# A change to a kernel

A Trainium2 kernel in raw Bass. Each change is traced through the code before it is run; then its result is given, and at the end why.

## The inputs

From the reference program:

~~~python
D_MODEL = 1024
BATCH = 1
SEQ = 512
DEPTH = 2
N_MIXERS = 2
N_SSD_LAYERS = (DEPTH + 1) // 2
N_ATTN_LAYERS = DEPTH // 2
SSD_EXPAND = 2
SSD_D_INNER = SSD_EXPAND * D_MODEL
SSD_HEADDIM = 64
SSD_HEADS = SSD_D_INNER // SSD_HEADDIM
SSD_D_STATE = 128
SSD_GROUPS = 8
SSD_HPG = SSD_HEADS // SSD_GROUPS
SSD_CONV = 5
SSD_CHUNK = 128
SSD_GN = SSD_GROUPS * SSD_D_STATE
SSD_CONV_DIM = SSD_D_INNER + 2 * SSD_GN
SSD_IN_DIM = SSD_D_INNER + SSD_CONV_DIM + 2 * SSD_HEADS
ATTN_HEADS = 8
ATTN_HEAD_DIM = 64
ATTN_V_HEAD = 2 * ATTN_HEAD_DIM
ATTN_QK_DIM = ATTN_HEADS * 2 * ATTN_HEAD_DIM
ATTN_V_DIM = ATTN_HEADS * ATTN_V_HEAD
ATTN_IN_DIM = 2 * ATTN_QK_DIM + 2 * ATTN_V_DIM
Q_BLOCK = 128
REL_BUCKETS = 32
REL_MAX_DIST = 128
RMS_EPS = 1e-6
kernel_name = "bidir_hybrid_ssd_diffattn_trunk"
_drawn_inputs = setup_inputs
def setup_inputs(seed: int = 0) -> dict:
    key = jax.random.key(seed)
    ks = jax.random.split(key, 20)
    f32 = jnp.float32
    nrm = lambda k, shape, scale: jax.random.normal(k, shape, f32) * scale
    NS, NA = N_SSD_LAYERS, N_ATTN_LAYERS
    x = jax.random.normal(ks[0], (BATCH, SEQ, D_MODEL), f32)
    norm_w = 1.0 + nrm(ks[1], (DEPTH, D_MODEL), 0.1)
    ssd_w_in = nrm(ks[2], (NS, D_MODEL, SSD_IN_DIM), D_MODEL ** -0.5)
    ssd_conv_w = nrm(ks[3], (NS, SSD_CONV, SSD_CONV_DIM), SSD_CONV ** -0.5)
    ssd_conv_b = nrm(ks[4], (NS, SSD_CONV_DIM), 0.02)
    dt0 = jnp.exp(jax.random.uniform(ks[5], (NS, 2, SSD_HEADS), f32)
                  * (math.log(0.1) - math.log(0.001)) + math.log(0.001))
    ssd_dt_bias = dt0 + jnp.log(-jnp.expm1(-dt0))
    ssd_a_log = jnp.log(jax.random.uniform(ks[6], (NS, 2, SSD_HEADS), f32, 1.0, 16.0))
    ssd_d = 1.0 + nrm(ks[7], (NS, SSD_HEADS), 0.1)
    ssd_norm_w = 1.0 + nrm(ks[8], (NS, SSD_D_INNER), 0.1)
    ssd_w_out = nrm(ks[9], (NS, SSD_D_INNER, D_MODEL), SSD_D_INNER ** -0.5)
    attn_w_in = nrm(ks[10], (NA, D_MODEL, ATTN_IN_DIM), D_MODEL ** -0.5)
    attn_q_norm = 1.0 + nrm(ks[11], (NA, ATTN_HEAD_DIM), 0.1)
    attn_k_norm = 1.0 + nrm(ks[12], (NA, ATTN_HEAD_DIM), 0.1)
    attn_lambda = nrm(ks[13], (NA, 4, ATTN_HEAD_DIM), 0.1)
    attn_subln = 1.0 + nrm(ks[14], (NA, ATTN_V_HEAD), 0.1)
    attn_w_out = nrm(ks[15], (NA, ATTN_V_DIM, D_MODEL), ATTN_V_DIM ** -0.5)
    rel_bias = nrm(ks[16], (REL_BUCKETS, ATTN_HEADS), 0.5)
    return {"x": x, "norm_w": norm_w,
            "ssd_w_in": ssd_w_in, "ssd_conv_w": ssd_conv_w, "ssd_conv_b": ssd_conv_b,
            "ssd_dt_bias": ssd_dt_bias, "ssd_a_log": ssd_a_log, "ssd_d": ssd_d,
            "ssd_norm_w": ssd_norm_w, "ssd_w_out": ssd_w_out,
            "attn_w_in": attn_w_in, "attn_q_norm": attn_q_norm, "attn_k_norm": attn_k_norm,
            "attn_lambda": attn_lambda, "attn_subln": attn_subln, "attn_w_out": attn_w_out,
            "rel_bias": rel_bias}
def setup_inputs(seed=0):
    import zlib
    import numpy as np
    out = dict(_drawn_inputs(seed))
    spreads = {}
    factors = {'attn_q_norm': 3.129, 'attn_k_norm': 3.475, 'attn_lambda': 8.0}
    for name, (base, spread) in spreads.items():
        noise = np.random.default_rng([zlib.crc32(name.encode()), seed]).standard_normal(out[name].shape)
        drawn = base * np.exp(spread * noise) if base else spread * noise
        out[name] = __import__('jax').numpy.asarray(drawn.astype(out[name].dtype))
    for name, factor in factors.items():
        out[name] = (out[name] * factor).astype(out[name].dtype)
    return out
~~~

## The kernel

This version passes the check below. Parts that the changes do not touch are left out, as marked.

~~~python
import math
from contextlib import ExitStack
from typing import NamedTuple
import numpy as np
import concourse.bass as bass
from concourse import mybir
F32 = mybir.dt.float32
F32R = mybir.dt.float32r
ALU = mybir.AluOpType
ACT = mybir.ActivationFunctionType
AXX = mybir.AxisListType.X
ds = bass.ds
P = 128
L = 512
NC = L // P
D = 1024
KT = D // P
EPS = 1e-6
RING = 4
AHEAD = 3
HEADS, HD, N = 32, 64, 128
GROUPS = 8
HPG = HEADS // GROUPS
# ... lines 24 to 26 left out
TAPS = 5
CT = (DI + 2 * GROUPS * N) // P
# ... lines 29 to 31 left out
UNITS_O1 = 2 * (DI // (2 * P))
AH = 8
SEG = 128
UPH = KT // 2
U_O1 = UNITS_SSD
U_AT = U_O1 + UNITS_O1
# ... lines 38 to 44 stand in the diff
SUM0 = 80
PC_W, PC_B, PC_NS, PC_N0, PC_N1, PC_D = 0, TAPS * CT, TAPS * CT + CT, TAPS * CT + CT + GT, \
    TAPS * CT + CT + GT + KT, TAPS * CT + CT + GT + 2 * KT
PC_END = PC_D + GT
class Unit(NamedTuple):
    m: object
    per: int
    c: int
    def plus(self, n):
        return Unit(self.m, self.per, self.c + n)
# ... lines 55 to 66 left out
def head_unit(m, half, p):
    return Unit(m, 2 * UPH, U_AT + UPH * (2 + half) + p)
def fixed(u):
    return Unit(0, RING, u)
# ... lines 71 to 79 left out
def build(nc, x, norm_w, ssd_w_in, ssd_conv_w, ssd_conv_b, ssd_dt_bias, ssd_a_log, ssd_d,
# ... lines 81 to 83 left out
    with stack:
        def sb(name, shape, dt=F32, where=stack):
            return where.enter_context(nc.sbuf_tensor(name, shape, dt))
        def sem(name):
            return stack.enter_context(nc.semaphore(name))
# ... lines 89 to 94 left out
        ident = sb("ident", [P, P])
        upto = sb("upto", [P, P])
        from_ = sb("from_", [P, P])
        ones = sb("ones", [P, P])
# ... lines 99 to 127 left out
        oT_hi = sb("oT_hi", [P, AH, L], F32R, att)
        oT_lo = sb("oT_lo", [P, AH, L], F32R, att)
        h = sb("h", [P, NC, D], F32, att)
        qkvz = sb("qkvz", [P, NC, 4 * SEG], F32, att)
        qk_sq = sb("qk_sq", [P, NC, 2 * SEG], F32, att)
        qT_hi = sb("qT_hi", [P, 2, L], F32R, att)
        qT_lo = sb("qT_lo", [P, 2, L], F32R, att)
        v_hi = sb("v_hi", [P, 2, NC, SEG], F32R, att)
        v_lo = sb("v_lo", [P, 2, NC, SEG], F32R, att)
        gate = sb("gate", [P, 2, NC, SEG], F32, att)
        ztan = sb("ztan", [P, NC, SEG], F32, att)
# ... lines 139 to 144 left out
        o_nat = sb("o_nat", [P, NC, SEG], F32, att)
        o_sq = sb("o_sq", [P, NC, SEG], F32, att)
        chan = sb("chan", [P, 4], F32, att)
        lamv = sb("lamv", [P, 4, HD], F32, att)
        stat = sb("stat", [P, 96], F32, att)
        part3 = sb("part3", [P, L], F32, att)
        att.close()
        out_sb = h
        partial = (qk_sq[:, 0:2, :].rearrange("p c n -> p (c n)"), qk_sq[:, 2:4, :].rearrange("p c n -> p (c n)"),
                   wbias[:, 0, 0:L], part3[:, :])
        bank = [stack.enter_context(nc.psum_tensor(f"bank{i}", [P, L], F32)) for i in range(8)]
# ... lines 156 to 172 left out
        hi_done, lo_done, unit_done = sem("hi_done"), sem("lo_done"), sem("unit_done")
        evac, conv_done, tan_done, silu_done = sem("evac"), sem("conv_done"), sem("tan_done"), sem("silu_done")
        tr_done, x_nat_in, rows_in, mask_done, exp_done, m_done = (
            sem("tr_done"), sem("x_nat_in"), sem("rows_in"), sem("mask_done"), sem("exp_done"), sem("m_done"))
        xdec_done, st_done, prev0_in, prev_done, diag_done, off_done = (
            sem("xdec_done"), sem("st_done"), sem("prev0_in"), sem("prev_done"), sem("diag_done"), sem("off_done"))
        sum_done, erows_sb, erows_out, edec_in, off_used, g_done, sq_in, sq_done = (
            sem("sum_done"), sem("erows_sb"), sem("erows_out"), sem("edec_in"), sem("off_used"), sem("g_done"), sem("sq_in"),
            sem("sq_done"))
        gs_hi, gs_done, ssq_mm, ssq_sb, rstdy, xres_in, h_half = (
            sem("gs_hi"), sem("gs_done"), sem("ssq_mm"), sem("ssq_sb"), sem("rstdy"), sem("xres_in"), sem("h_half"))
        att_in, att_consts = sem("att_in"), sem("att_consts")
        h_ss, h_ms, h_rstd, hT_done, hT_hi, hT_lo = (
            sem("h_ss"), sem("h_ms"), sem("h_rstd"), sem("hT_done"), sem("hT_hi"), sem("hT_lo"))
        bias_in = [sem(f"bias_in{i}") for i in range(2)]
        qkvz_in, qk_sqd, qk_ms, qk_rs, qk_ready, tqk_done, qk_hi, qk_lo = (
            sem("qkvz_in"), sem("qk_sqd"), sem("qk_ms"), sem("qk_rs"), sem("qk_ready"), sem("tqk_done"),
            sem("qk_hi"), sem("qk_lo"))
        v_hi_done, v_lo_done, ztan_done, gate_done = (
            sem("v_hi_done"), sem("v_lo_done"), sem("ztan_done"), sem("gate_done"))
        s_done, smax, e_done, a_done, t_done, at_hi, at_lo, pv_done = (
            sem("s_done"), sem("smax"), sem("e_done"), sem("a_done"), sem("t_done"), sem("at_hi"),
            sem("at_lo"), sem("pv_done"))
        o_copied, o_back = sem("o_copied"), sem("o_back")
        o_sqd, o_ms, o_rs, og_done, ot_done, ot_hi, ot_lo = (
# ... lines 198 to 204 stand in the diff
                self.eng, self.s, self.n, self.off = eng, s, 0, 0
            def __call__(self, ins):
                self.n += 1
                ins.then_inc(self.s, 1)
                self.eng.wait_ge(self.s, self.off + self.n)
# ... lines 210 to 227 left out
        cw = ssd_conv_w[0].rearrange("k (t c) -> (k t) c", c=P)
        par_rows = ((stage[:, 0:P], cw[0:P, :]),
                    (stage[0:32, P:2 * P], cw[P:P + 32, :]),
                    (stage[32:64, P:2 * P], ssd_conv_b.rearrange("a (t c) -> (a t) c", c=P)),
                    (stage[64:80, P:2 * P], ssd_norm_w.rearrange("a (t c) -> (a t) c", c=P)),
# ... lines 233 to 238 stand in the diff
        a_part = bank[4][:, NC * 2 * HEADS:NC * 2 * HEADS + 2 * HEADS]
        f_rows = bias_fill[:, 0:2 * L]
        relb = bias_fill[:, 2 * L:2 * L + BUCKETS]
        def f32(ap):
            return ap.bitcast(F32)
        def flat(t):
            return t[:, :, :, :].rearrange("p c d n -> p (c d n)")
        def flat3(t):
            return (t if isinstance(t, bass.AP) else t[:, :, :]).rearrange("p c n -> p (c n)")
# ... lines 248 to 277 left out
        def _(sp):
# ... lines 279 to 323 left out
            def load_bias(m, half):
                after(sp, smax, m * (2 * NC) + (half - 1) * NC)
                src = bass.AP(tensor=bias_rows.tensor, offset=m * (4 * L) + half * 2 * L, ap=[[1, P], [1, BW]])
                sp.dma_start(wbias[:, half, :], src).then_inc(bias_in[half], 16)
            def head_loads(m, half):
                if not (isinstance(m, int) and m < 0):
                    load_bias(m, half)
                for p in range(UPH):
                    u = head_unit(m, half, p)
                    free_raw(u)
                    for kk in range(2):
                        sp.dma_start(w_raw_2[u.slot][:, kk, :].rearrange("p (s n) -> p s n", s=4),
                                     awin[:, 2 * p + kk, :, ds((m * 2 + 2 + half) * SEG, SEG)])\
# ... lines 337 to 339 left out
            sp.wait_ge(bias_out, 16)
            head_loads(0, 0)
            head_loads(0, 1)
            with sp.Fori(1, 3) as m:
                head_loads(m, 0)
                head_loads(m, 1)
            for n in range(UPH * 2):
# ... lines 347 to 355 stand in the diff
        @block.gpsimd
        def _(pool):
            own = Own(pool, own_p)
            for dst, src in par_rows[3:]:
                pool.dma_start(dst, src).then_inc(par_in_p, 16)
            nc.gpsimd.memset(expo[:, :], -0.5)
            nc.gpsimd.memset(ones[:, :], 1.0)
            nc.gpsimd.memset(upto[:, :], 1.0)
            nc.gpsimd.memset(from_[:, :], 1.0)
            own(nc.gpsimd.memset(ident[:, :], 0.0))
            nc.gpsimd.affine_select(out=ident[:, :], in_=ident[:, :], compare_op=ALU.not_equal, fill=1.0,
# ... lines 367 to 379 left out
            def power(dst, src, n):
                return nc.gpsimd.tensor_tensor(dst, src, expo[:, 0:n], ALU.pow)
# ... lines 382 to 384 left out
            def split_lo(u):
                s = u.slot
                pool.wait_ge(hi_done, u.u + 1)
                nc.gpsimd.tensor_tensor(w_lo[:, s, :], w_raw[:, s, :], f32(w_hi[:, s, :]), ALU.subtract)\
                    .then_inc(lo_done, 1)
# ... lines 390 to 445 left out
            for n in range(UNITS_O1):
# ... lines 447 to 449 left out
                if n == 6:
                    squares(GROUPS - 1)
                    pool.wait_ge(ssq_sb, 1)
                    power(small[:, 16:20], small[:, 12:16], NC).then_inc(rstdy, 1)
            pool.wait_ge(h_ms, 1)
            power(small[:, 36:40], small[:, 32:36], NC).then_inc(h_rstd, 1)
            def head_norm_squares(a):
                pool.wait_ge(qkvz_in, a * NC + NC)
                nc.gpsimd.tensor_tensor(qk_sq[:, :, :], qkvz[:, :, 0:2 * SEG], qkvz[:, :, 0:2 * SEG],
                                        ALU.mult).then_inc(qk_sqd, 1)
            def stage_ops(m, half, s, has):
                it = m * 2 + 2 + half
                if s == 1:
                    if has(1):
                        pool.wait_ge(qk_ms, it)
                        power(stat[:, 16:32], stat[:, 0:16], 4 * NC).then_inc(qk_rs, 1)
                par_ = (half + 1) % 2
                if s == 3 and has(3):
                    pool.wait_ge(o_ms, it - 2)
                    power(stat[:, 52:56], stat[:, 48:52], NC).then_inc(o_rs, 1)
                if s == 2:
                    if has(1):
# ... lines 472 to 503 stand in the diff
            def split_hi(u):
                s = u.slot
                act.wait_ge(raw_in[s], u.loaded)
                after(act, unit_done, u.plus(1 - RING).u)
                if isinstance(u.m, int) and u.u == 3:
                    act.wait_ge(dt_mm, 1)
                nc.scalar.copy(w_hi[:, s, :], w_raw[:, s, :]).then_inc(hi_done, 1)
# ... lines 511 to 523 left out
            nc.scalar.copy(dtw_two[:, :, 0, :], dtw_raw).then_inc(dtw_hi, 1)
# ... lines 525 to 528 left out
            for k in range(KT):
                act.wait_ge(hn_t, k + 1)
                nc.scalar.activation(hn_hi[:, k, :], bank[k][:, :], ACT.Copy,
                                     scale=par[:, PC_N0 + k:PC_N0 + k + 1]).then_inc(hn_hi_done, 1)
# ... lines 533 to 541 left out
            def evacuate(m, half, slot):
# ... lines 543 to 552 left out
                nc.scalar.activation(c_acc[:, p, :], b[:, :], ACT.Identity,
                                     bias=par[:, ds(t + PC_B, 1)],
                                     scale=par[:, ds(t + (PC_W + TAPS // 2 * CT), 1)]).then_inc(evac, 1)
# ... lines 556 to 595 left out
            def exps(g, r):
                if isinstance(g, int) and g == 0:
                    act.wait_ge(mask_first, r + 1)
                else:
                    act.wait_ge(mask_done, (g - 1) * HPG + r + 1)
                if r < 2:
                    after(act, g_done, g * 2 - 1 + r)
                else:
                    act.wait_ge(sum_done, g * HPG + r - 1)
                for d in range(2):
                    for c in range(NC):
                        part = rows[:, d * HPG + r, c * P:(c + 1) * P]
                        dst = bank[6 + r % 2][:, c * P:(c + 1) * P] if d else part
                        ins = nc.scalar.activation(dst, part, ACT.Exp, bias=da[:, c, d, ds(g * HPG + r, 1)])
                ins.then_inc(exp_done, 1)
            def next_hi(k):
                act.wait_ge(hT_done, k + 1)
                nc.scalar.activation(hn_hi[:, k, :], bank[k][:, :], ACT.Copy,
                                     scale=par[:, PC_N1 + k:PC_N1 + k + 1]).then_inc(hT_hi, 1)
            def gated_hi(t):
# ... lines 616 to 620 left out
                nc.scalar.activation(dst, gT[:, t, :], ACT.Copy,
                                     scale=par[:, PC_NS + t:PC_NS + t + 1]).then_inc(gs_hi, 1)
# ... lines 623 to 694 left out
            for i in range(2 * NC):
                act.wait_ge(h_half, i + 1)
                hf, c = divmod(i, NC)
# ... lines 698 to 704 left out
            nc.scalar.activation(stat[:, 60:62], stat[:, 60:62], ACT.Exp).then_inc(sp_a, 1)
            act.wait_ge(h_rstd, 1)
            def exps(hd, q, par_):
                act.wait_ge(smax, hd * NC + q + 1)
                after(act, a_done, hd * NC + q)
                for j in range(2):
                    total = SUM0 + par_ * NC + q if j == 0 else 41
                    nc.scalar.activation(ex[:, j, :], sbias[:, j, :], ACT.Exp, bias=stat[:, 36 + j:37 + j],
                                         accum_out=stat[:, total:total + 1]).then_inc(e_done, 1)
            def probs_hi(hd, q):
                act.wait_ge(t_done, hd * NC + q + 1)
# ... lines 716 to 725 stand in the diff
                if s == 0 and has(3):
                    act.wait_ge(pv_done, it - 2)
                    after(act, og_done, it - 3)
                    nc.scalar.copy(o_chan[:, :], bank[7][:, :]).then_inc(o_copied, 1)
                if s == 1 and has(2):
                    probs_hi(it - 2, 1)
                    exps(it - 2, 2, two)
                if s == 2:
                    if has(1):
                        act.wait_ge(qkvz_in, it * NC)
                        after(act, pv_done, it - 2)
                        nc.scalar.copy(v_hi[:, one, :, :], qkvz[:, :, 2 * SEG:3 * SEG]).then_inc(v_hi_done, 1)
                        after(act, gate_done, it - 1)
                        nc.scalar.activation(ztan[:, :, :], qkvz[:, :, 3 * SEG:4 * SEG], ACT.Tanh, scale=0.5)\
                            .then_inc(ztan_done, 1)
                    if has(3):
                        act.wait_ge(o_back, it - 2)
                        nc.scalar.activation(o_chan[:, :], bank[7][:, :], ACT.Square).then_inc(o_sqd, 1)
# ... lines 744 to 746 left out
                if s == 4 and has(1):
                    for j in range(2):
                        act.wait_ge(tqk_done, (it - 1) * 2 + j + 1)
                        after(act, s_done, (it - 1) * 2 * NC)
                        if j == 0:
                            nc.scalar.activation(qT_hi[:, 0, :], bank[4][:, :], ACT.Copy, scale=chan[:, 3:4])\
                                .then_inc(qk_hi, 1)
                        else:
                            nc.scalar.copy(qT_hi[:, 1, :], bank[5][:, :]).then_inc(qk_hi, 1)
                if s == 5:
                    if has(3):
                        act.wait_ge(ot_done, it - 2)
                        nc.scalar.activation(oT_hi_flat[:, ds((it - 3) * L, L)], bank[7][:, :], ACT.Copy,
                                             scale=chan[:, 2:3]).then_inc(ot_hi, 1)
                    if has(2):
# ... lines 762 to 769 stand in the diff
                        after(act, tqk_done, it * 2)
                        after(act, v_lo_done, it)
                        after(act, gate_done, it)
                        for c in range(NC):
                            nc.scalar.activation(qkvz[:, c, :], bank[c][:, :], ACT.Copy,
                                                 scale=small[:, 36 + c:37 + c]).then_inc(qkvz_in, 1)
                    if has(1):
                        exps(it - 1, 1, one)
                        probs_hi(it - 1, 0)
            def head_iteration(m, half, it=None):
                def has(back):
# ... lines 781 to 798 stand in the diff
            V = nc.vector
            def mean_square(c):
                dve.wait_ge(ss_done, c + 1)
                V.tensor_scalar(small[:, 4 + c:5 + c], small[:, c:c + 1], 1.0 / D, EPS, ALU.mult, ALU.add)\
                    .then_inc(ms_done, 1)
            def normalise(c):
                dve.wait_ge(rstd_done, c + 1)
                w = D if c < NC - 1 else 512
                V.tensor_scalar(xs[:, c, 0:w], xs[:, c, 0:w], small[:, 8 + c:9 + c], None, ALU.mult)\
# ... lines 808 to 863 left out
            def silu(m, half, slot):
                u = ssd_unit(m, half, slot)
                par_ = (1 + half) % 2
# ... lines 867 to 1048 left out
            def biased(hd, q, par_):
                w = wbias[:, par_, :]
                w = bass.AP(tensor=w.tensor, offset=w.offset + L - 1 + q * P, ap=[w.ap[0], [-1, L]])
                after(dve, e_done, (hd * NC + q) * 2)
                dve.wait_ge(s_done, (hd * NC + q) * 2 + 2)
                V.memset(stat[:, 34:35], 0.0)
                for j in range(2):
                    ins = V.tensor_tensor_reduce(
                        out=sbias[:, j, :], in0=bank[4 + j][:, :], in1=w, scale=1.0,
                        scalar=-3.0e38, op0=ALU.add, op1=ALU.max, accum_out=stat[:, 32 + j:33 + j])
                own(ins)
                V.tensor_scalar(stat[:, 36:38], stat[:, 32:34], -1.0, None, ALU.mult).then_inc(smax, 1)
            def combine(hd, q, par_):
                dve.wait_ge(e_done, (hd * NC + q) * 2 + 2)
                after(dve, t_done, hd * NC + q - 1)
                total = stat[:, SUM0 + par_ * NC + q:SUM0 + par_ * NC + q + 1]
                own(V.reciprocal(stat[:, 45:46], stat[:, 41:42]))
                own(V.tensor_scalar(stat[:, 46:47], stat[:, 45:46], total, neg_lam, ALU.mult, ALU.mult))
                V.scalar_tensor_tensor(am[:, q % 2, :], ex[:, 1, :], stat[:, 46:47], ex[:, 0, :],
                                       ALU.mult, ALU.add).then_inc(a_done, 1)
            def probs_lo(hd, q):
                dve.wait_ge(at_hi, hd * NC + q + 1)
                V.tensor_tensor(aT_lo[:, :, q * P:(q + 1) * P], by_block(bank[6]),
                                f32(aT_hi[:, :, q * P:(q + 1) * P]), ALU.subtract).then_inc(at_lo, 1)
            def stage_ops(m, half, s, has):
                it = m * 2 + 2 + half
                one, two = (half + 1) % 2, half
                if s == 0 and has(1):
                    dve.wait_ge(qk_sqd, it)
                    own(V.reduce_sum(stat[:, 64:80], qk_sq[:, :, :].rearrange("p c (s n) -> p (c s) n", n=HD),
                                     axis=AXX))
# ... lines 1080 to 1084 left out
                if s == 2:
                    if has(1):
                        qk = qkvz[:, :, 0:2 * SEG].rearrange("p c (s n) -> p c s n", n=HD)
# ... lines 1088 to 1093 left out
                if s == 3:
# ... lines 1095 to 1097 left out
                    if has(3):
                        total = stat[:, SUM0 + one * NC:SUM0 + (one + 1) * NC]
# ... lines 1100 to 1134 left out
                if s == 6 and has(1):
                    dve.wait_ge(ztan_done, it)
                    V.scalar_tensor_tensor(gate[:, one, :, :], ztan[:, :, :], 1.0, qkvz[:, :, 3 * SEG:4 * SEG],
                                           ALU.add, ALU.mult).then_inc(gate_done, 1)
# ... lines 1139 to 1143 left out
            def head_iteration(m, half, it=None):
                def has(back):
                    return it is None or 0 <= it - back < AH
                for s in range(8):
                    if s == 4 and has(1):
                        dve.wait_ge(bias_in[(half + 1) % 2], (m + 1) * 16 + 16 * half)
                    stage_ops(m, half, s, has)
            for it in range(4):
                head_iteration(it // 2 - 1, it % 2, it)
            OWN_H = 2 * (4 * (1 + 2) + 2)
            with dve.Fori(1, 3) as m:
                own.enter(m - 1, OWN_H)
# ... lines 1156 to 1170 stand in the diff
            passes = ((0, 0), (0, 1), (1, 0))
            def product(dst, a, b, first, last):
                for n, (i, j) in enumerate(passes):
                    ins = T.matmul(dst, a[i], b[j], start=first and n == 0, stop=last and n == 2)
                return ins
# ... lines 1176 to 1186 left out
            T.transpose(bank[7][:, P:P + 112], stage[0:112, P:2 * P], ident[0:112, 0:112]).then_inc(par_t, 1)
# ... lines 1188 to 1310 left out
            def next_t(k):
                for c in range(NC):
                    ins = T.transpose(bank[k][:, c * P:(c + 1) * P], h[:, c, k * P:(k + 1) * P], ident[:, :])
                ins.then_inc(hT_done, 1)
# ... lines 1315 to 1347 left out
            def head_unit_part(u, it_free, p, kk):
                if kk == 0:
                    pe.wait_ge(lo_done, u.u + 1)
                k = 2 * p + kk
                w = tuple(t[:, u.slot, kk * 512:kk * 512 + 512] for t in (w_hi, w_lo))
                for c in range(NC):
                    if k == 0:
                        after(pe, qkvz_in, it_free + c + 1)
                    ins = product(bank[c][:, :], col(hn, k, c), w, k == 0, k == KT - 1)
                if kk == 1:
                    ins.then_inc(unit_done, 1)
            def scores(hd, q):
                pe.wait_ge(qk_lo, hd * 2 + 2)
                after(pe, smax, hd * NC + q)
                for j in range(2):
                    rs = slice(j * HD, (j + 1) * HD)
                    a = (qT_hi[rs, 0, q * P:(q + 1) * P], qT_lo[rs, 0, q * P:(q + 1) * P])
                    product(bank[4 + j][:, :], a, (qT_hi[rs, 1, :], qT_lo[rs, 1, :]), True, True)\
                        .then_inc(s_done, 1)
            def probs_t(hd, q):
                pe.wait_ge(a_done, hd * NC + q + 1)
                after(pe, at_lo, hd * NC + q)
                for c in range(NC):
                    ins = T.transpose(bank[6][:, c * P:(c + 1) * P], am[:, q % 2, c * P:(c + 1) * P], ident[:, :])
                ins.then_inc(t_done, 1)
            def values(hd, par_):
                pe.wait_ge(at_lo, hd * NC + NC)
                pe.wait_ge(v_lo_done, hd + 1)
                after(pe, ot_lo, hd)
                for c in range(NC):
                    ins = product(bank[7][:, :], (v_hi[:, par_, c, :], v_lo[:, par_, c, :]),
                                  (aT_hi[:, c, :], aT_lo[:, c, :]), c == 0, c == NC - 1)
                ins.then_inc(pv_done, 1)
            def o_natural(hd):
                pe.wait_ge(o_copied, hd + 1)
                for c in range(NC):
                    ins = T.transpose(bank[7][:, c * P:(c + 1) * P], o_chan[:, c * P:(c + 1) * P], ident[:, :])
                ins.then_inc(o_back, 1)
            def o_channels(hd):
                pe.wait_ge(og_done, hd + 1)
                for c in range(NC):
                    ins = T.transpose(bank[7][:, c * P:(c + 1) * P], o_nat[:, c, :], ident[:, :])
                ins.then_inc(ot_done, 1)
            def qk_channels(hd):
                pe.wait_ge(qk_ready, hd + 1)
                after(pe, smax, hd * NC)
                for j in range(2):
                    for c in range(NC):
                        ins = T.transpose(bank[4 + j][:, c * P:(c + 1) * P],
                                          qkvz[:, c, j * SEG:(j + 1) * SEG], ident[:, :])
                    ins.then_inc(tqk_done, 1)
            def stage_ops(m, half, s, has):
# ... lines 1400 to 1419 left out
                if s == 7:
                    if has(1):
                        scores(it - 1, 1)
                    if has(2):
                        values(it - 2, half)
                    if has(1):
                        probs_t(it - 1, 0)
            def out2(n, kk, rows_, done=None):
                hf, kp = O2_UNITS[n]
                u = fixed(U_O2 + n)
                k = 2 * kp + kk
# ... lines 1431 to 1510 stand in the diff
def kernel(**inputs):
    import numpy as _np
    import concourse.bacc as _bacc
    from concourse import mybir as _mybir
    from concourse.bass_utils import run_bass_kernel_spmd as _run
    nc = _bacc.Bacc("TRN2", target_bir_lowering=False, num_devices=1)
# ... lines 1517 to 1525 left out
~~~

## The check

Each version is built for the chip and then run in the instruction-level simulator with its race detector on. The run must end, and the outputs must be finite and agree with the reference within bounds. A version can fail by a data race, a semaphore race, a deadlock, NaN or inf, wrong values, a read of memory that it has not written, or a refusal by the build. The simulator fills memory that was never written with NaN and refuses most reads of bytes that still belong to an earlier tile.

## Change 1, to the kernel above

~~~diff
--- before.py
+++ after.py
@@ -38,7 +38,6 @@
 U_O2 = U_AT + AH * UPH
 U_END = U_O2 + 2 * (AH // 2)
 O2_UNITS = ((0, 0), (0, 1), (0, 2), (1, 0), (1, 1), (1, 2), (0, 3), (1, 3))
-O2_SPLITS = {(AH, 0): 3, (AH, 2): 4, (AH, 4): 5, (AH + 1, 0): 6, (AH + 1, 2): 7}
 LAM_INIT = 0.8 - 0.6 * math.exp(-0.3 * 1)
 BUCKETS, MAX_DIST = 32, 128
 BW = 2 * L - P
@@ -198,7 +197,9 @@
             sem("o_sqd"), sem("o_ms"), sem("o_rs"), sem("og_done"), sem("ot_done"),
             sem("ot_hi"), sem("ot_lo"))
         out_mm, res_done, out_done = sem("out_mm"), sem("res_done"), sem("out_done")
-        part_in, part_done = sem("part_in"), sem("part_done")
+        part_mm, part_in, part_done = sem("part_mm"), sem("part_in"), sem("part_done")
+        gate_t, gate_in, u_done, osq_mm, hf1_mm, hf1_in, k6_mm = (
+            sem("gate_t"), sem("gate_in"), sem("u_done"), sem("osq_mm"), sem("hf1_mm"), sem("hf1_in"), sem("k6_mm"))
         own_v, own_a, own_p = sem("own_v"), sem("own_a"), sem("own_p")
         class Own:
             def __init__(self, eng, s):
@@ -233,6 +234,8 @@
                     (stage[80:96, P:2 * P], norm_w.rearrange("a (t c) -> (a t) c", c=P)),
                     (stage[96:112, 2 * P:2 * P + 2], ssd_d.rearrange("a (t c) -> (a t) c", c=2)))
         o_chan = o_sq[:, :, :].rearrange("p c n -> p (c n)")
+        u_last = o_nat[:, :, :].rearrange("p c n -> p (c n)")
+        gate_ch = ztan[:, :, :].rearrange("p c n -> p (c n)")
         dtw_two = w_hi[:, 3, :].rearrange("p (k t n) -> p k t n", k=KT, t=2)
         dtw_raw = w_raw[:, 3, 0:KT * 2 * HEADS].rearrange("p (k n) -> p k n", k=KT)
         ln_part = bank[4][:, 0:NC * 2 * HEADS]
@@ -347,9 +350,9 @@
                 if n % UPH == 0:
                     load_bias(3, n // UPH)
                 out_load(fixed(U_O2 + n), awout, *O2_UNITS[n])
-            for hf in range(2):
+            for hf in (1, 0):
                 for c in range(NC):
-                    sp.wait_ge(res_done, hf * NC + c + 1)
+                    sp.wait_ge(res_done, (1 - hf) * NC + c + 1)
                     sp.dma_start(out_rows[:, c, hf * 512:hf * 512 + 512],
                                  out_sb[:, c, hf * 512:hf * 512 + 512]).then_inc(out_done, 16)
             sp.wait_ge(out_done, 16 * 2 * NC)
@@ -472,32 +475,45 @@
                         pool.wait_ge(v_hi_done, it)
                         nc.gpsimd.tensor_tensor(v_lo[:, par_, :, :], qkvz[:, :, 2 * SEG:3 * SEG],
                                                 f32(v_hi[:, par_, :, :]), ALU.subtract).then_inc(v_lo_done, 1)
-            def add_partial():
-                for c in range(NC):
-                    pool.wait_ge(part_in, c + 1)
-                    part = out_sb[:, c, 0:512]
-                    nc.gpsimd.tensor_tensor(part, part, partial[c], ALU.add).then_inc(part_done, 1)
             def head_iteration(m, half, it=None):
                 def has(back):
                     return it is None or 0 <= it - back < AH
                 for s in range(8):
-                    if it == AH + 2 and s == 0:
-                        add_partial()
                     if s == 0 and has(1):
                         head_norm_squares(m * 2 + 1 + half)
                     if s % 2 == 0:
-                        if it is None or it < AH:
-                            split_lo(head_unit(m, half, s // 2).plus(AHEAD))
-                        elif (it, s) in O2_SPLITS:
-                            split_lo(fixed(U_O2 + O2_SPLITS[it, s]))
+                        split_lo(head_unit(m, half, s // 2).plus(AHEAD))
                     stage_ops(m, half, s, has)
             for it in range(4):
                 head_iteration(it // 2 - 1, it % 2, it)
             with pool.Fori(1, 3) as m:
                 head_iteration(m, 0)
                 head_iteration(m, 1)
-            for it in range(AH, AH + 3):
-                head_iteration(it // 2 - 1, it % 2, it)
+            split_lo(fixed(U_O2 + 3))
+            head_norm_squares(AH - 1)
+            pool.wait_ge(qk_ms, AH)
+            power(stat[:, 16:32], stat[:, 0:16], 4 * NC).then_inc(qk_rs, 1)
+            pool.wait_ge(v_hi_done, AH)
+            nc.gpsimd.tensor_tensor(v_lo[:, 1, :, :], qkvz[:, :, 2 * SEG:3 * SEG], f32(v_hi[:, 1, :, :]),
+                                    ALU.subtract).then_inc(v_lo_done, 1)
+            def o_power(hd):
+                pool.wait_ge(o_ms, hd + 1)
+                power(stat[:, 52:56], stat[:, 48:52], NC).then_inc(o_rs, 1)
+            def add_partial(n):
+                for c in range(NC):
+                    pool.wait_ge(part_in, n + c + 1)
+                    part = out_sb[:, c, 0:512]
+                    nc.gpsimd.tensor_tensor(part, part, partial[c], ALU.add).then_inc(part_done, 1)
+            o_power(AH - 3)
+            split_lo(fixed(U_O2 + 4))
+            split_lo(fixed(U_O2 + 5))
+            add_partial(0)
+            split_lo(fixed(U_O2 + 6))
+            o_power(AH - 2)
+            split_lo(fixed(U_O2 + 7))
+            o_power(AH - 1)
+            pool.wait_ge(part_done, NC)
+            add_partial(NC)
         @block.scalar
         def _(act):
             own = Own(act, own_a)
@@ -716,10 +732,6 @@
                 if q == 0:
                     after(act, pv_done, hd)
                 nc.scalar.copy(aT_hi[:, :, q * P:(q + 1) * P], by_block(bank[6])).then_inc(at_hi, 1)
-            def partial_sums():
-                act.wait_ge(unit_done, U_O2 + 3)
-                for c in range(NC):
-                    nc.scalar.copy(partial[c], bank[c][:, :]).then_inc(part_in, 1)
             def stage_ops(m, half, s, has):
                 it = m * 2 + 2 + half
                 one, two = (half + 1) % 2, half
@@ -762,8 +774,6 @@
                         probs_hi(it - 2, 3)
                     if has(1):
                         exps(it - 1, 0, one)
-                if s == 6 and isinstance(it, int) and it == AH:
-                    partial_sums()
                 if s == 7:
                     if has(0):
                         act.wait_ge(unit_done, it * UPH + (U_AT + UPH))
@@ -781,18 +791,76 @@
                     return it is None or 0 <= it - back < AH
                 for s in range(8):
                     if s % 2 == 0:
-                        if it is None or it < AH:
-                            split_hi(head_unit(m, half, s // 2).plus(AHEAD))
-                        elif (it, s) in O2_SPLITS:
-                            split_hi(fixed(U_O2 + O2_SPLITS[it, s]))
+                        split_hi(head_unit(m, half, s // 2).plus(AHEAD))
                     stage_ops(m, half, s, has)
             for it in range(4):
                 head_iteration(it // 2 - 1, it % 2, it)
             with act.Fori(1, 3) as m:
                 head_iteration(m, 0)
                 head_iteration(m, 1)
-            for it in range(AH, AH + 3):
-                head_iteration(it // 2 - 1, it % 2, it)
+            def o_copy(hd):
+                act.wait_ge(pv_done, hd + 1)
+                act.wait_ge(og_done, hd)
+                nc.scalar.copy(o_chan[:, :], bank[7][:, :]).then_inc(o_copied, 1)
+            def o_square(hd):
+                act.wait_ge(o_back, hd + 1)
+                nc.scalar.activation(o_chan[:, :], bank[7][:, :], ACT.Square).then_inc(o_sqd, 1)
+            def o_hi(hd):
+                act.wait_ge(ot_done, hd + 1)
+                nc.scalar.activation(oT_hi[:, hd, :], bank[7][:, :], ACT.Copy, scale=chan[:, 2:3]).then_inc(ot_hi, 1)
+            def partial_sum(c):
+                if c < NC - 1:
+                    act.wait_ge(part_mm, c + 1)
+                else:
+                    act.wait_ge(unit_done, U_O2 + 3)
+                nc.scalar.copy(partial[c], bank[c][:, :]).then_inc(part_in, 1)
+            split_hi(fixed(U_O2 + 3))
+            o_copy(AH - 3)
+            act.wait_ge(qkvz_in, AH * NC)
+            nc.scalar.copy(v_hi[:, 1, :, :], qkvz[:, :, 2 * SEG:3 * SEG]).then_inc(v_hi_done, 1)
+            act.wait_ge(gate_done, AH - 1)
+            nc.scalar.activation(ztan[:, :, :], qkvz[:, :, 3 * SEG:4 * SEG], ACT.Tanh, scale=0.5).then_inc(ztan_done, 1)
+            probs_hi(AH - 2, 1)
+            exps(AH - 2, 2, 0)
+            o_square(AH - 3)
+            split_hi(fixed(U_O2 + 4))
+            probs_hi(AH - 2, 2)
+            exps(AH - 2, 3, 0)
+            act.wait_ge(s_done, (AH - 1) * 2 * NC)
+            act.wait_ge(tqk_done, AH * 2 - 1)
+            nc.scalar.activation(qT_hi[:, 0, :], bank[4][:, :], ACT.Copy, scale=chan[:, 3:4]).then_inc(qk_hi, 1)
+            act.wait_ge(tqk_done, AH * 2)
+            nc.scalar.copy(qT_hi[:, 1, :], bank[5][:, :]).then_inc(qk_hi, 1)
+            o_hi(AH - 3)
+            probs_hi(AH - 2, 3)
+            partial_sum(0)
+            partial_sum(1)
+            exps(AH - 1, 0, 1)
+            act.wait_ge(gate_t, 1)
+            nc.scalar.activation(gate_ch, bank[7][:, :], ACT.Copy, scale=chan[:, 2:3]).then_inc(gate_in, 1)
+            partial_sum(2)
+            partial_sum(3)
+            split_hi(fixed(U_O2 + 5))
+            exps(AH - 1, 1, 1)
+            o_copy(AH - 2)
+            probs_hi(AH - 1, 0)
+            split_hi(fixed(U_O2 + 6))
+            o_square(AH - 2)
+            probs_hi(AH - 1, 1)
+            exps(AH - 1, 2, 1)
+            split_hi(fixed(U_O2 + 7))
+            o_hi(AH - 2)
+            probs_hi(AH - 1, 2)
+            exps(AH - 1, 3, 1)
+            probs_hi(AH - 1, 3)
+            act.wait_ge(pv_done, AH)
+            nc.scalar.activation(o_chan[:, :], bank[7][:, :], ACT.Square).then_inc(o_sqd, 1)
+            act.wait_ge(u_done, 1)
+            nc.scalar.copy(oT_hi[:, AH - 1, :], u_last).then_inc(ot_hi, 1)
+            for c in range(NC):
+                act.wait_ge(k6_mm, c + 1)
+                act.wait_ge(part_done, c + 1)
+                nc.scalar.copy(partial[c], bank[4 + c][:, :]).then_inc(part_in, 1)
         @block.vector
         def _(dve):
             own = Own(dve, own_v)
@@ -1156,15 +1224,91 @@
                 head_iteration(m, 0)
                 head_iteration(m, 1)
             own.leave(2)
-            for it in range(AH, AH + 3):
-                head_iteration(it // 2 - 1, it % 2, it)
-            for hf in range(2):
+            def o_sums(hd, par_):
+                total = stat[:, SUM0 + par_ * NC:SUM0 + (par_ + 1) * NC]
+                V.scalar_tensor_tensor(stat[:, 88:92], total, EPS, total, ALU.mult, ALU.mult)
+                dve.wait_ge(o_sqd, hd + 1)
+                own(V.reduce_sum(stat[:, 56:60], o_sq[:, :, :], axis=AXX))
+                V.scalar_tensor_tensor(stat[:, 48:52], stat[:, 56:60], 1.0 / SEG, stat[:, 88:92],
+                                       ALU.mult, ALU.add).then_inc(o_ms, 1)
+            def o_gated(hd, par_):
+                dve.wait_ge(o_rs, hd + 1)
+                dve.wait_ge(ot_done, hd)
                 for c in range(NC):
-                    dve.wait_ge(out_mm, hf * NC + c + 1)
+                    ins = V.scalar_tensor_tensor(o_nat[:, c, :], bank[7][:, c * SEG:(c + 1) * SEG],
+                                                 stat[:, 52 + c:53 + c], gate[:, par_, c, :], ALU.mult, ALU.mult)
+                ins.then_inc(og_done, 1)
+            def o_lo(hd):
+                dve.wait_ge(ot_hi, hd + 1)
+                V.scalar_tensor_tensor(oT_lo[:, hd, :], bank[7][:, :], chan[:, 2:3], f32(oT_hi[:, hd, :]),
+                                       ALU.mult, ALU.subtract).then_inc(ot_lo, 1)
+            dve.wait_ge(qk_sqd, AH)
+            own(V.reduce_sum(stat[:, 64:80], qk_sq[:, :, :].rearrange("p c (s n) -> p (c s) n", n=HD), axis=AXX))
+            V.tensor_scalar(stat[:, 0:16], stat[:, 64:80], 1.0 / HD, EPS, ALU.mult, ALU.add).then_inc(qk_ms, 1)
+            dve.wait_ge(ztan_done, AH)
+            V.scalar_tensor_tensor(ztan[:, :, :], ztan[:, :, :], 1.0, qkvz[:, :, 3 * SEG:4 * SEG],
+                                   ALU.add, ALU.mult).then_inc(gate_done, 1)
+            biased(AH - 2, 2, 0)
+            probs_lo(AH - 2, 1)
+            qk = qkvz[:, :, 0:2 * SEG].rearrange("p c (s n) -> p c s n", n=HD)
+            dve.wait_ge(qk_rs, AH)
+            V.tensor_tensor(qk, qk, stat[:, 16:32].rearrange("p (c s) -> p c s", c=NC)
+                            .unsqueeze(3).to_broadcast([P, NC, 4, HD]), ALU.mult).then_inc(qk_ready, 1)
+            combine(AH - 2, 2, 0)
+            o_sums(AH - 3, 1)
+            biased(AH - 2, 3, 0)
+            probs_lo(AH - 2, 2)
+            o_gated(AH - 3, 1)
+            combine(AH - 2, 3, 0)
+            dve.wait_ge(qk_hi, AH * 2 - 1)
+            V.scalar_tensor_tensor(qT_lo[:, 0, :], bank[4][:, :], chan[:, 3:4], f32(qT_hi[:, 0, :]),
+                                   ALU.mult, ALU.subtract).then_inc(qk_lo, 1)
+            dve.wait_ge(qk_hi, AH * 2)
+            V.tensor_tensor(qT_lo[:, 1, :], bank[5][:, :], f32(qT_hi[:, 1, :]), ALU.subtract).then_inc(qk_lo, 1)
+            o_lo(AH - 3)
+            dve.wait_ge(bias_in[1], 16 * AH // 2)
+            biased(AH - 1, 0, 1)
+            probs_lo(AH - 2, 3)
+            combine(AH - 1, 0, 1)
+            biased(AH - 1, 1, 1)
+            combine(AH - 1, 1, 1)
+            probs_lo(AH - 1, 0)
+            biased(AH - 1, 2, 1)
+            o_sums(AH - 2, 0)
+            probs_lo(AH - 1, 1)
+            combine(AH - 1, 2, 1)
+            o_gated(AH - 2, 0)
+            biased(AH - 1, 3, 1)
+            o_lo(AH - 2)
+            probs_lo(AH - 1, 2)
+            combine(AH - 1, 3, 1)
+            probs_lo(AH - 1, 3)
+            total = stat[:, SUM0 + NC:SUM0 + 2 * NC]
+            V.scalar_tensor_tensor(stat[:, 88:92], total, EPS, total, ALU.mult, ALU.mult)
+            for c in range(NC):
+                part = out_sb[:, c, 512:1024]
+                dve.wait_ge(hf1_mm, c + 1)
+                V.tensor_tensor(part, bank[c][:, :], part, ALU.add).then_inc(hf1_in, 1)
+            dve.wait_ge(pv_done, AH)
+            dve.wait_ge(gate_in, 1)
+            V.tensor_tensor(u_last, bank[7][:, :], gate_ch, ALU.mult).then_inc(u_done, 1)
+            dve.wait_ge(u_done, 1)
+            dve.wait_ge(ot_hi, AH)
+            V.tensor_tensor(oT_lo[:, AH - 1, :], u_last, f32(oT_hi[:, AH - 1, :]), ALU.subtract).then_inc(ot_lo, 1)
+            dve.wait_ge(osq_mm, 1)
+            V.scalar_tensor_tensor(stat[:, 48:52], bank[3][:, 0:NC], 1.0 / SEG, stat[:, 88:92],
+                                   ALU.mult, ALU.add).then_inc(o_ms, 1)
+            dve.wait_ge(o_rs, AH)
+            for hf in (1, 0):
+                for c in range(NC):
+                    dve.wait_ge(out_mm, (1 - hf) * NC + c + 1)
                     if hf == 0:
-                        dve.wait_ge(part_done, c + 1)
+                        dve.wait_ge(part_done, NC + c + 1)
+                    else:
+                        dve.wait_ge(hf1_in, c + 1)
                     part = out_sb[:, c, hf * 512:hf * 512 + 512]
-                    V.tensor_tensor(part, bank[4 - 4 * hf + c][:, :], part, ALU.add).then_inc(res_done, 1)
+                    V.scalar_tensor_tensor(part, bank[4 - 4 * hf + c][:, :], stat[:, 52 + c:53 + c], part,
+                                           ALU.mult, ALU.add).then_inc(res_done, 1)
         @block.tensor
         def _(pe):
             T = nc.tensor
@@ -1431,80 +1575,94 @@
                 pe.wait_ge(lo_done, u.u + 1)
                 pe.wait_ge(ot_lo, k + 1)
                 w = tuple(t[:, u.slot, kk * 512:kk * 512 + 512] for t in (w_hi, w_lo))
+                if n == 0 and kk == 0:
+                    pe.wait_ge(qkvz_in, AH * NC)
                 for c in rows_:
                     if n == 3 and kk == 0:
                         pe.wait_ge(part_in, c + 1)
                     ins = product(bank[(4 if n == 6 else 0) + c][:, :], col((oT_hi, oT_lo), k, c), w,
-                                  k == 0 or (n == 6 and kk == 0), k == AH - 1 or (n == 2 and kk == 1))
+                                  k in (0, AH - 1) or n == 6, k >= AH - 2 or (n == 2 and kk == 1))
                 if done is not None:
                     ins.then_inc(done, 1)
             every = range(NC)
-            def ahead(it, s):
-                if it == AH:
-                    if s == 0:
-                        pe.wait_ge(qkvz_in, AH * NC)
-                    if s < 4:
-                        out2(s // 2, s % 2, every, unit_done if s % 2 else None)
-                    if s == 4:
-                        out2(2, 0, (0, 1))
-                    if s == 5:
-                        out2(2, 0, (2, 3))
-                    if s == 6:
-                        out2(2, 1, every, unit_done)
-                    if s == 7:
-                        out2(3, 0, every)
-                elif it == AH + 1:
-                    if s == 0:
-                        out2(3, 1, every, unit_done)
-                    if s == 2:
-                        out2(4, 0, every)
-                    if s == 3:
-                        out2(4, 1, every, unit_done)
-                    if s == 4:
-                        out2(5, 0, every)
-                    if s == 5:
-                        out2(5, 1, (0, 1))
-                    if s == 6:
-                        out2(5, 1, (2, 3), unit_done)
-                else:
-                    if s == 0:
-                        pe.wait_ge(smax, AH * NC)
-                        out2(6, 0, (0,))
-                    if s == 2:
-                        out2(7, 0, every)
-                        out2(6, 0, (1,))
-                    if s == 6:
-                        pe.wait_ge(at_lo, AH * NC)
-                        out2(6, 0, (2,))
             def head_iteration(m, half, it=None):
                 def has(back):
                     return it is None or 0 <= it - back < AH
                 for s in range(8):
-                    if it is None or it < AH:
-                        if it == 0 and s == 4:
-                            pe.wait_ge(hT_lo, KT)
-                        head_unit_part(head_unit(m, half, s // 2), (m * 2 + 1 + half) * NC, s // 2, s % 2)
-                        if it == 0 and s == 1:
-                            pe.wait_ge(h_half, 2 * NC)
-                            for k in range(NC, KT):
-                                next_t(k)
-                    else:
-                        ahead(it, s)
+                    if it == 0 and s == 4:
+                        pe.wait_ge(hT_lo, KT)
+                    head_unit_part(head_unit(m, half, s // 2), (m * 2 + 1 + half) * NC, s // 2, s % 2)
+                    if it == 0 and s == 1:
+                        pe.wait_ge(h_half, 2 * NC)
+                        for k in range(NC, KT):
+                            next_t(k)
                     stage_ops(m, half, s, has)
             for it in range(4):
                 head_iteration(it // 2 - 1, it % 2, it)
             with pe.Fori(1, 3) as m:
                 head_iteration(m, 0)
                 head_iteration(m, 1)
-            for it in range(AH, AH + 3):
-                head_iteration(it // 2 - 1, it % 2, it)
-            pe.wait_ge(ot_lo, AH)
-            for c in (0, 1, 2):
+            out2(0, 0, every)
+            out2(0, 1, every, unit_done)
+            scores(AH - 2, 2)
+            o_natural(AH - 3)
+            probs_t(AH - 2, 1)
+            out2(1, 0, every)
+            out2(1, 1, (0, 1))
+            scores(AH - 2, 3)
+            probs_t(AH - 2, 2)
+            out2(1, 1, (2, 3), unit_done)
+            qk_channels(AH - 1)
+            out2(2, 0, every)
+            o_channels(AH - 3)
+            probs_t(AH - 2, 3)
+            scores(AH - 1, 0)
+            out2(2, 1, (0,), part_mm)
+            out2(2, 1, (1,), part_mm)
+            pe.wait_ge(gate_done, AH)
+            for c in every:
+                ins = T.transpose(bank[7][:, c * P:(c + 1) * P], ztan[:, c, :], ident[:, :])
+            ins.then_inc(gate_t, 1)
+            out2(2, 1, (2,), part_mm)
+            out2(2, 1, (3,), unit_done)
+            scores(AH - 1, 1)
+            pe.wait_ge(gate_in, 1)
+            values(AH - 2, 0)
+            probs_t(AH - 1, 0)
+            out2(3, 0, every)
+            out2(3, 1, every, unit_done)
+            scores(AH - 1, 2)
+            o_natural(AH - 2)
+            probs_t(AH - 1, 1)
+            out2(4, 0, every)
+            out2(4, 1, every, unit_done)
+            scores(AH - 1, 3)
+            o_channels(AH - 2)
+            probs_t(AH - 1, 2)
+            out2(5, 0, every)
+            out2(5, 1, every)
+            probs_t(AH - 1, 3)
+            for c in every:
+                out2(7, 0, (c,), hf1_mm)
+            values(AH - 1, 1)
+            pe.wait_ge(smax, AH * NC)
+            out2(6, 0, (0,), k6_mm)
+            out2(6, 0, (1,), k6_mm)
+            pe.wait_ge(o_sqd, AH)
+            pe.wait_ge(hf1_in, NC)
+            for c in every:
+                ins = T.matmul(bank[3][:, c:c + 1], o_chan[:, c * P:(c + 1) * P], ones[:, 0:1], start=True, stop=True)
+            ins.then_inc(osq_mm, 1)
+            out2(6, 0, (2,), k6_mm)
+            pe.wait_ge(u_done, 1)
+            out2(6, 0, (3,), k6_mm)
+            for c in every:
+                if c == NC - 1:
+                    pe.wait_ge(o_ms, AH)
+                out2(7, 1, (c,), out_mm)
+            for c in every:
+                pe.wait_ge(part_in, NC + c + 1)
                 out2(6, 1, (c,), out_mm)
-            out2(6, 0, (3,))
-            out2(6, 1, (3,), out_mm)
-            for c in every:
-                out2(7, 1, (c,), out_mm)
 INPUTS = ["x", "norm_w", "ssd_w_in", "ssd_conv_w", "ssd_conv_b", "ssd_dt_bias", "ssd_a_log", "ssd_d",
           "ssd_norm_w", "ssd_w_out", "attn_w_in", "attn_q_norm", "attn_k_norm", "attn_lambda",
           "attn_subln", "attn_w_out", "rel_bias"]
~~~

### Trace

1. The hunks, in order.
- `O2_SPLITS` goes.
- New semaphores: `part_mm`, `gate_t`, `gate_in`, `u_done`, `osq_mm`, `hf1_mm`, `hf1_in`, `k6_mm`.
- `u_last` views `o_nat`; `gate_ch` views `ztan`.
- SP stores column half 1 first.
- Pool: unrolled tail with splits 3 to 7, `o_power`, and `add_partial` twice.
- ACT: unrolled tail, per-bank `partial_sum`, a transposed gate, and a second use of `partial[c]` from banks 4 to 7.
- DVE: unrolled tail, gate computed in place in `ztan`, unnormalised `u_last`, final row scale `stat[:, 52+c]`.
- PE: new start/stop rule in `out2`, gate transposes into bank 7, four one-column matmuls into bank 3, hf1 before hf0.

2. Ring of weight units. The loop's last split is `U_AT + 28 + 3 + 3 = U_O2+2`, so the tail starts correctly at `U_O2+3`. `unit_done` is raised by units 0, 1, 2, 3 and 4 only. Does a removed increment (unit 5) starve a wait? `split_hi` of unit 7 waits for `plus(1 - RING)`, that is U_O2+4, which `out2(3, 1, every, unit_done)` reaches. Units 4, 5 and 6 need U_O2+1, +2 and +3. The last `partial_sum` needs U_O2+3. No wait asks for more.

3. Accumulation flags. `O2_UNITS` gives n=0..2 hf0 k0..5, n=3..5 hf1 k0..5, n=6 hf0 k6,7 and n=7 hf1 k6,7.
- hf0 starts at k=0 and stops at n=2, kk=1.
- hf1 starts at k=0 in banks 0 to 3. k=6 has start False and stop True, so it adds onto k0..5. k=7 starts afresh.
- n=6 starts for both k, in banks 4 to 7.
Each closed sum is read before its restart. `part_in` c+1 guards n=3, `hf1_in` NC guards (7,1), and `part_in` NC+c+1 guards (6,1). The flags close.

4. Values. Head 7 is `u = o * gate_ch`, with `chan[:, 2:3]` already in the gate, and its row scale is applied after the projection. The other heads are in k0..6 and unscaled here. DVE adds hf1 k0..6 to `out_sb`. Pool adds hf0 k0..5 and then k6. Only the k7 bank is multiplied by `stat[:, 52 + c]`. The one-column matmul gives, for row r, the sum over channels of o squared, in column c of bank 3. With 1/SEG and `total*EPS*total`, this is the same mean square that `o_sums` forms. The algebra holds. `ones` is memset to 1.0 and no printed line rewrites it.

5. PE, ACT and DVE through the first tail trips.
- `scores(6,2)` needs smax 26. DVE then does `biased(6,2)` (smax 27), which needs e_done 52 and s_done 54.
- Before it, DVE needs ztan_done 8. ACT gives that after `o_copy(5)` (pv_done 6, og_done 5), with no PE work still owed.
- `probs_t(6,1)` gives t_done 26, `probs_hi` at_hi 26, `probs_lo` at_lo 26. ACT `exps(6,2)` takes smax 27, and `combine` gives a_done 27.
- `o_sums(5)` needs o_sqd 6; `o_natural(5)` stands before `probs_t(6,1)` on PE.
- `scores(6,3)` needs smax 27, and `biased(6,3)` gives 28. `qk_channels(7)` needs qk_ready 8 and smax 28.
No cycle. Loop-end `combine(6,1)` and `probs_lo(6,0)` are in omitted DVE lines.

6. Middle trips. ACT takes `partial_sum(0)` and `(1)` on part_mm 1 and 2, then `exps(7,0)` on smax 29. `scores(7,0)` is issued before those part_mm matmuls, after qk_lo 16. The gate transposes need gate_done 8, raised early on DVE. `values(6,0)` needs at_lo 28, and `probs_lo(6,3)` stands before `combine(7,0)`. `probs_t(7,0)` needs a_done 29, from e_done 58. Then `out2(3,0)` needs part_in 4, and ACT's partials 2 and 3 wait only for PE work already issued. Closed.

7. Last trips. Pool's `add_partial(0)` needs part_in 4, so split 6 follows. `o_power(6)` needs o_ms 7, and split 7 needs hi_done for unit 7, which ACT issues after `exps(7,2)`. `out2(7,0)` has lo_done U_O2+8 and ot_lo 7. DVE then needs hf1_mm 1..4, pv_done 8 and gate_in. ACT squares, waits u_done and raises ot_hi 8. DVE raises ot_lo 8 and waits osq_mm. PE reaches it after o_sqd 8 and hf1_in 4. Bank 3 is rewritten only after o_ms 8, and o_rs 8 comes from Pool. All ends are reached.

8. Buffer reuse.
- `partial[0]` and `[1]` are `qk_sq`. DVE's reduction precedes qk_ready 8, which PE waited for before part_mm.
- `partial[2]` is `wbias[:, 0]`. Its last reader is `biased(6,3)`, and PE held smax 28 before part_mm 3.
- The second use waits `part_done` c+1. Pool waits part_done NC before rereading its own sums.
- `gate_ch` overwrites `ztan` after `gate_t`.
- `u_last` overwrites `o_nat` after pv_done 8, and PE issued `o_channels(6)` before that.
- `o_chan`: `o_sums(6)` read it before o_ms 7, hence before og_done 7 and pv_done 8.
- `stat` total columns of parity 1: `o_sums(5,1)` precedes smax 29, which `exps(7,0,1)` awaits.
- `stat[:, 88:92]` is written long before its read. DVE's wait on its own `u_done` lies between, as the pipeline rule on same-engine read-after-write demands. `hf1_in` does the same for `out_sb`.

9. Bank 7. The gate transposes follow `out2(2,1,(0,))`, which waited ot_lo 6, so head 5's last reader is done. `values(6)` waits gate_in. `values(7)` waits ot_lo 7. After pv_done 8, ACT runs `Square` on bank 7 and DVE runs `u_last = bank[7] * gate_ch`. Is any order set between these two? None: both wait for the same `pv_done`. The Trainium skill's "PSUM — Partial Sum Buffer" page says that two engines reading one bank and quadrant together raise the collision error on silicon. Neither access writes bank 7, so no bytes change under a reader. The next writer, `out2(6, 0, (3,), k6_mm)`, has waited o_sqd 8 and u_done 1. Whether the simulator's detector counts two reads is not settled by the printed lines.

10. k6 into banks 4 and 5 waits smax 32. Bank 6 is free by at_lo 32. Each new semaphore is raised by one engine in queue order. The one-column fp32 matmul writes fp32 into a single bank, and no new Pool operand is in PSUM. Legal.

11. Weighing. Waits, flags, reuse and algebra close. The riskiest new access is DVE's read of bank 7 beside ACT's `Square`. Its write hazards close with `pe.wait_ge(o_sqd, AH)` and `pe.wait_ge(u_done, 1)`, and only the read-read overlap stays open. A pass is expected, with a bank conflict as the main alternative.

Verdict before the run: it passes the check (chance of passing: 69 in 100).

### Result

The version failed with a data race.

~~~text
PsumBankConflict: PSUM bank conflict (core 0): DVE READ(bank7) and the earlier Activation READ(bank7) both use PSUM bank 7, partitions 0-31, and nothing orders them: the earlier instruction is Activation instruction #773 and engine DVE is only synchronized with Activation instructions through #772.
Prior Instruction I-3012 : ACT Activation wait:S[pv_done]>=8 out=[dt.float32@o_sq_set:[[512, 128], [1, 512]]] in=[dt.float32@bank7_set:[[512, 128], [1, 512]], 0, 1, 0] func=ActivationFunctionType.Square  update:S[o_sqd]++1
Current Instruction I-4962 : DVE TensorTensor wait:S[gate_in]>=1 out=[dt.float32@o_nat_set:[[512, 128], [1, 512]]] in=[dt.float32@bank7_set:[[512, 128], [1, 512]], dt.float32@ztan_set:[[512, 128], [1, 512]]] op=AluOpType.mult  update:S[u_done]++1
  Fil
~~~

## Trying a fix

Step 9 found this overlap: after `pv_done` 8, Activation #773, the `Square` raising `o_sqd`, and DVE's `TensorTensor` raising `u_done` both read bank 7. The race detector counts it. DVE needs `o_sqd` at AH; ACT cannot wait for `u_done` first without moving its later square.

~~~diff
--- before.py
+++ after.py
@@ -1292,4 +1292,5 @@
             dve.wait_ge(pv_done, AH)
             dve.wait_ge(gate_in, 1)
+            dve.wait_ge(o_sqd, AH)
             V.tensor_tensor(u_last, bank[7][:, :], gate_ch, ALU.mult).then_inc(u_done, 1)
             dve.wait_ge(u_done, 1)
~~~

`o_sqd` 8 is raised when ACT's last `Square` ends, so DVE's read of bank 7 comes after it. No cycle forms: ACT's waits before that `Square` need only `pv_done` 8 and earlier work, and ACT awaits `u_done` afterwards. No bytes or counts change. The remaining risk is a fault later in the tail, at banks 3 to 7 or the second use of `partial`, that this first stop hid; the printed waits appear to cover those. Chance of passing: 86 in 100.

The patched version passed the check.

The run confirms that DVE's wait on `o_sqd` at AH removes the conflict, and no further fault showed; the patched version was not run on a chip. The wait cures the fault. It gives up only the overlap of `Square` with the `u_last` product, which the bank rule forbids. ACT's `Square` could instead move below `act.wait_ge(u_done, 1)`, without its `pv_done` wait.

## Why change 1 failed

The rule is that two engines' accesses to one PSUM bank and quadrant must be ordered, reads against reads included. The check enforces it, and the Trainium skill's PSUM page states it.

Before the change, Pool's `pool.wait_ge(o_ms, it - 2)` and `o_rs` stood between ACT's square and, likely, DVE's normalising read, which is not printed there; `o_sums` and `o_gated` show that chain, which begins with DVE's own wait on `o_sqd`.

A chip could be harmed. The page reports ScalarE-read with VectorE-read raising `PSUM_COLLISION`, with mostly wrong data. Nothing keeps the two reads apart after their shared wait; this pair was not run on a chip.

The trace in hindsight. Step 9 found the exact pair, wrote "None: both wait for the same `pv_done`", and cited the page's collision rule. It then weakened that with "no bytes change under a reader" and left the detector's view of two reads open. Changed bytes are not the criterion, and the run shows that the race detector counts two reads too. The printed waits already sufficed: `gate_in` comes from an earlier ACT instruction, and nothing else that DVE waits for follows the `Square`. The missing order was certain from the code alone.

Step 11 named this overlap as the one open point and still expected a pass. The write-side closers that it cites, `o_sqd` and `u_done` on PE, say nothing about ACT against DVE. The patched version adds that `o_sqd` wait on DVE itself. The numbers of steps 2 and 5 hold: `smax` 26 and 28, `s_done` 54, `e_done` 52, and `unit_done` raised by units 0 to 4.

To carry over. When a change shortens a chain so that ACT and DVE each read one PSUM bank after the same PE semaphore, look for a wait by one, directly or through other engines, on the other's completion; two unordered reads of one bank and quadrant are a conflict even though nobody writes it.
